# Gated linear attention, squared-ReLU feed-forward, gated per-layer embedding, final norm

A Trainium2 kernel in Tile, and a series of changes to it. Each change is traced through the code, then its result is given.

The kernel takes 512 tokens of width 2048 through a four-head gated linear attention layer, a feed-forward layer in eight chunks of 1024 columns, a gated embedding and a final norm. Large matmuls split each operand into a `hi` and a `lo` float32r part and add three products per step in PSUM, six banks of tag `"mm"` holding projections and two of tag `"at"` holding scores, transposes and sums. Weights stream on the sync queue through `raw`, `whi` and `wlo` slots, while the activations share the 34 slots of tag `"s"` in `spool`. The generators `decay`, `scores` and `outputs` are advanced by `step(bg)` between weight blocks, so attention work is interleaved with projections. Semaphores are generated from the tile accesses, and a tile that finds no free slot waits until an earlier tile of its tag has had its last access.

## The inputs

The reference program's inputs, by name, type and shape:

~~~text
x: float32 [1, 512, 2048]
p: float32 [1, 1, 512, 256]
norm_mix: float32 [1, 2048]
norm_mlp: float32 [1, 2048]
norm_ple: float32 [1, 2048]
norm_final: float32 [2048]
w_up: float32 [1, 2048, 8192]
w_down: float32 [1, 8192, 2048]
w_ple_proj: float32 [1, 256, 2048]
w_ple_gate: float32 [1, 2048, 2048]
gla_w_in: float32 [1, 2048, 6160]
gla_w_gk2: float32 [1, 16, 1024]
gla_b_gk: float32 [1, 1024]
gla_gn: float32 [1, 512]
gla_w_out: float32 [1, 2048, 2048]
hgrn_lb_logits: float32 [1, 2048]
hgrn_w_in: float32 [0, 2048, 8192]
hgrn_gn: float32 [0, 128]
hgrn_w_out: float32 [0, 2048, 2048]
ssm_w_in: float32 [0, 2048, 10304]
ssm_conv_w: float32 [0, 4, 6144]
ssm_conv_b: float32 [0, 6144]
ssm_dt_bias: float32 [0, 64]
ssm_a_log: float32 [0, 64]
ssm_d: float32 [0, 64]
ssm_norm: float32 [0, 4096]
ssm_w_out: float32 [0, 4096, 2048]
~~~

## The kernel

This version passes the check below.

~~~python
from contextlib import ExitStack
import numpy as np
import concourse.bass as bass
import concourse.tile as tile
from concourse import mybir
from concourse._compat import with_exitstack
F32 = mybir.dt.float32
F32R = mybir.dt.float32r
U8 = mybir.dt.uint8
I32 = mybir.dt.int32
AF = mybir.ActivationFunctionType
ALU = mybir.AluOpType
P = 128
T = 512
D = 2048
DFF = 8192
NK = D // P
NTT = T // P
H = 4
DK = 256
DV = 512
RANK = 16
PLE = 256
EPS = 1e-6
QUARTERS = (16, 4, 1)
REGIONS = ((0, 96), (96, 160), (160, 192))
FFC = 1024
NFK = FFC // P
_INS = [
    "x", "p", "norm_mix", "norm_mlp", "norm_ple", "norm_final", "w_up", "w_down",
    "w_ple_proj", "w_ple_gate", "gla_w_in", "gla_w_gk2", "gla_b_gk", "gla_gn", "gla_w_out",
]
def shape_constants():
    ident = np.eye(P, dtype=np.float32)
    restart = np.ones((P, T), np.float32)
    restart[:, ::P] = 0.0
    s = np.arange(P)[:, None]
    masks = []
    for h in QUARTERS:
        m = np.zeros((P, 2, 192), np.float32)
        for i, (a, b) in enumerate(REGIONS):
            blk = np.arange(b - a) // ((3 - i) * h)
            m[:, :, a:b] = ((s // (4 * h) == blk) & (s % (4 * h) // h == i))[:, None, :]
        masks.append(m.reshape(P, -1))
    masks.append(np.tile(np.eye(P, dtype=np.float32), (1, NTT)))
    return ident, restart, np.ascontiguousarray(np.concatenate(masks, axis=1))
@with_exitstack
def trunk_kernel(ctx, tc, a, out):
    nc = tc.nc
    const = ctx.enter_context(tc.tile_pool(name="const", bufs=1))
    wpool = ctx.enter_context(tc.tile_pool(name="wpool", bufs=4))
    spool = ctx.enter_context(tc.tile_pool(name="spool", bufs=34))
    small = ctx.enter_context(tc.tile_pool(name="small", bufs=8))
    scope = ExitStack()
    apool = scope.enter_context(tc.tile_pool(name="apool", bufs=2))
    mm = ctx.enter_context(tc.tile_pool(name="mm", bufs=6, space=bass.MemoryType.PSUM))
    at = ctx.enter_context(tc.tile_pool(name="at", bufs=2, space=bass.MemoryType.PSUM))
    dram = ctx.enter_context(tc.tile_pool(name="dram", bufs=1, space=bass.MemoryType.DRAM))
    def slot(shape, name, dtype=F32):
        return spool.tile(shape, dtype, tag="s", name=name)
    def tiny(shape, name):
        return small.tile(shape, F32, tag="tiny", name=name)
    def bank(name):
        return mm.tile([P, 512], F32, tag="mm", name=name)
    def abank(name):
        return at.tile([P, 512], F32, tag="at", name=name)
    ident = const.tile([P, P], F32, name="ident")
    nc.sync.dma_start(ident, a["c_ident"])
    ones = const.tile([P, P], F32, name="ones")
    nc.vector.memset(ones, 1.0)
    VOFF = {}
    vcols = const.tile([P, 64], F32, name="vcols")
    off = 0
    for n in ("norm_mix", "norm_mlp", "norm_ple", "gla_b_gk", "gla_gn"):
        VOFF[n] = off
        off += a[n].shape[1] // P
    vrows = [const.tile([n, P], F32, name=f"vrows{b}") for b, n in enumerate((16, off - 16))]
    for n in VOFF:
        k = a[n].shape[1] // P
        eng, dst = (nc.scalar, vrows[0]) if n == "norm_mix" else (nc.gpsimd, vrows[1][VOFF[n] - 16:VOFF[n] - 16 + k, :])
        eng.dma_start(dst, a[n].rearrange("o (k p) -> (o k) p", p=P))
    def vec_columns(b):
        n, o = ((16, 0), (off - 16, 16))[b]
        ps = bank(f"ps_vec{b}")
        nc.tensor.transpose(out=ps[:, :n], in_=vrows[b], identity=ident[:n, :n])
        nc.vector.tensor_copy(vcols[:, o:o + n], ps[:, :n])
    def vec(n, k):
        return vcols[:, VOFF[n] + k:VOFF[n] + k + 1]
    restart = const.tile([P, T], F32, name="restart")
    masks = const.tile([P, 384 * len(QUARTERS) + T], U8, name="masks")
    att_diag = const.tile([P, T], F32, name="att_diag")
    xT_d = dram.tile([NK, P, T], F32, name="xT_d")
    gated_d = dram.tile([NK, P, T], F32, name="gated_d")
    def load_w(src, shape, name):
        raw = wpool.tile(shape, F32, tag="raw", name=f"raw_{name}", bufs=3)
        nc.sync.dma_start(raw, src)
        hi = wpool.tile(shape, F32R, tag="whi", name=f"whi_{name}")
        nc.scalar.copy(hi, raw)
        lo = wpool.tile(shape, F32R, tag="wlo", name=f"wlo_{name}")
        nc.vector.tensor_tensor(out=lo, in0=raw, in1=hi.bitcast(F32), op=ALU.subtract)
        return hi, lo
    def w_rows(w, k0, nk, c0, nc_):
        return w[k0 * P:(k0 + nk) * P, c0:c0 + nc_].rearrange("(k p) c -> p k c", p=P)
    def mm3(ps, wa, wb, first, last):
        nc.tensor.matmul(ps, lhsT=wa[0], rhs=wb[0], start=first, stop=False)
        nc.tensor.matmul(ps, lhsT=wa[0], rhs=wb[1], start=False, stop=False)
        nc.tensor.matmul(ps, lhsT=wa[1], rhs=wb[0], start=False, stop=last)
    def hl(t):
        return t[:, 0, :], t[:, 1, :]
    def step(bg):
        if bg is not None:
            next(bg, None)
    def proj_a(w, k0, xs, c0, ncols, evac, bg=None, name="pa"):
        n = len(xs)
        for g in range(ncols // 256):
            pss = [bank(f"ps_{name}{g}_{i}") for i in range(2)]
            for k4 in range(n // 4):
                hi, lo = load_w(w_rows(w, k0 + 4 * k4, 4, c0 + 256 * g, 256), [P, 4, 256], f"{name}{g}_{k4}")
                for kk in range(4):
                    k = 4 * k4 + kk
                    for i in range(2):
                        s = slice(i * P, (i + 1) * P)
                        mm3(pss[i], (hi[:, kk, s], lo[:, kk, s]), hl(xs[k]), k == 0, k == n - 1)
                step(bg)
            for i in range(2):
                evac(2 * g + i, pss[i])
    def proj_b(w, xs, c0, evac, bg=None, name="pb"):
        n = len(xs)
        pss = [bank(f"ps_{name}_{t}") for t in range(NTT)]
        for k2 in range(n // 2):
            hi, lo = load_w(w_rows(w, 2 * k2, 2, c0, 512), [P, 2, 512], f"{name}_{k2}")
            for kk in range(2):
                k = 2 * k2 + kk
                for t in range(NTT):
                    s = slice(t * P, (t + 1) * P)
                    xh, xl = hl(xs[k])
                    mm3(pss[t], (xh[:, s], xl[:, s]), (hi[:, kk, :], lo[:, kk, :]), k == 0, k == n - 1)
            step(bg)
        for t in range(NTT):
            evac(t, pss[t])
    def rstd_of(ssum, n, w, name):
        ms = tiny([P, w], f"ms_{name}")
        nc.vector.tensor_scalar(out=ms, in0=ssum, scalar1=1.0 / n, scalar2=EPS, op0=ALU.mult, op1=ALU.add)
        hb = small.tile([P, w], I32, tag="tiny", name=f"hb_{name}")
        nc.vector.tensor_single_scalar(hb, ms.bitcast(I32), 1, op=ALU.arith_shift_right)
        y = tiny([P, w], f"y0_{name}")
        nc.vector.tensor_scalar(
            out=y.bitcast(I32), in0=hb, scalar1=-1.0, scalar2=float(0x5F3759DF), op0=ALU.mult, op1=ALU.add)
        for i in range(3):
            u = tiny([P, w], f"u{i}_{name}")
            nc.vector.tensor_tensor(out=u, in0=y, in1=y, op=ALU.mult)
            nc.vector.scalar_tensor_tensor(out=u, in0=ms, scalar=-0.5, in1=u, op0=ALU.mult, op1=ALU.mult)
            y2 = tiny([P, w], f"y{i + 1}_{name}")
            nc.vector.scalar_tensor_tensor(out=y2, in0=u, scalar=1.5, in1=y, op0=ALU.add, op1=ALU.mult)
            y = y2
        return y
    def token_sums(sq, name):
        ps = abank(f"ps_ts_{name}")
        for t in range(NTT):
            nc.tensor.matmul(ps[:, t:t + 1], lhsT=sq[:, t * P:(t + 1) * P], rhs=ones[:, :1], start=True, stop=True)
        return ps[:, :NTT]
    def bcast(r, dst, name):
        dg = slot([P, NTT, P], f"dg_{name}")
        nc.vector.tensor_tensor(
            out=dg, in0=ident.unsqueeze(1).broadcast_to([P, NTT, P]),
            in1=r.unsqueeze(2).broadcast_to([P, NTT, P]), op=ALU.mult)
        ps = abank(f"ps_bc_{name}")
        nc.tensor.matmul(ps, lhsT=ones, rhs=dg.rearrange("p a b -> p (a b)"), start=True, stop=True)
        nc.scalar.copy(dst, ps)
    x2 = a["x"].rearrange("o t d -> (o t) d")
    w_in = a["gla_w_in"].rearrange("o k c -> (o k) c")
    rb = const.tile([P, T], F32, name="rb")
    rtok = const.tile([P, NTT], F32, name="rtok")
    ssq = const.tile([P, 8, NTT], F32, name="ssq")
    X = [None] * NK
    def load(shape, name):
        return wpool.tile(shape, F32, tag="ld", name=name, bufs=3)
    xc = [None] * (NK // 2)
    def x_load(cc):
        xc[cc] = load([P, NTT, 256], f"x_{cc}")
        nc.sync.dma_start(xc[cc], x2[:, cc * 256:(cc + 1) * 256].rearrange("(j p) c -> p j c", p=P))
    def x_tile(k):
        ps = abank(f"ps_xT{k}")
        for j in range(NTT):
            nc.tensor.transpose(
                out=ps[:, j * P:(j + 1) * P], in_=xc[k // 2][:, j, (k % 2) * P:(k % 2 + 1) * P], identity=ident)
        if k == 0:
            vec_columns(0)
        xt = slot([P, 2, T], f"X_{k}", F32R)
        nc.scalar.activation(out=xt[:, 0, :], in_=ps, func=AF.Copy, scale=vec("norm_mix", k))
        nc.vector.scalar_tensor_tensor(
            out=xt[:, 1, :], in0=ps, scalar=vec("norm_mix", k), in1=xt[:, 0, :].bitcast(F32),
            op0=ALU.mult, op1=ALU.subtract)
        X[k] = xt
        raw = slot([P, T], f"xr_{k}")
        nc.vector.tensor_copy(raw, ps)
        nc.gpsimd.dma_start(xT_d[k], raw)
    def x_squares(cc):
        junk = slot([P, NTT, 256], f"xsq_{cc}")
        for j in range(NTT):
            nc.scalar.activation(
                out=junk[:, j, :], in_=xc[cc][:, j, :], func=AF.Square, accum_out=ssq[:, cc, j:j + 1])
    q = [None] * H
    k_ = [None] * H
    v = [None] * H
    og = [None] * H
    c_ = [None] * H
    def evac_q(h):
        q[h] = slot([P, 2, T], f"q_{h}")
        def f(i, ps):
            nc.vector.scalar_tensor_tensor(
                out=q[h][:, i, :], in0=ps, scalar=DK ** -0.5, in1=rb, op0=ALU.mult, op1=ALU.mult)
        return f
    def evac_k(h):
        k_[h] = slot([P, 2, T], f"k_{h}")
        def f(i, ps):
            nc.vector.tensor_tensor(out=k_[h][:, i, :], in0=ps, in1=rb, op=ALU.mult)
        return f
    ps_lr = bank("ps_lr")
    pss = [bank(f"ps_qk0_{i}") for i in range(4)]
    wqk = [None] * (NK // 4)
    def qk_weights(k4):
        wqk[k4] = [
            load_w(w_rows(w_in, 4 * k4, 4, 1024 * b, 256), [P, 4, 256], f"qk0_{b}_{k4}") for b in range(2)]
    def low_rank(k):
        wt = ws[k // 8][:, k % 8, :]
        if k:
            nc.tensor.matmul(ps_lr[:96, :], lhsT=wt[:, :96], rhs=X[k][:, 1, :], start=False, stop=False)
        nc.tensor.matmul(ps_lr, lhsT=wt, rhs=X[k][:, 0, :], start=k == 0, stop=k == NK - 1)
        if not k:
            nc.tensor.matmul(ps_lr[:96, :], lhsT=wt[:, :96], rhs=X[k][:, 1, :], start=False, stop=False)
    x_load(0)
    x_tile(0)
    qk_weights(0)
    x_tile(1)
    x_load(1)
    x_squares(0)
    ready = 2
    for k in range(NK):
        if k % 4 == 2 and k < NK - 2:
            qk_weights(k // 4 + 1)
        for i in range(4):
            hi, lo = wqk[k // 4][i // 2]
            s = slice((i % 2) * P, (i % 2 + 1) * P)
            mm3(pss[i], (hi[:, k % 4, s], lo[:, k % 4, s]), hl(X[k]), k == 0, k == NK - 1)
        if k == 0:
            vec_columns(1)
            lr_raw = slot([P, NK, RANK], "lr_raw")
            nc.gpsimd.dma_start(lr_raw, w_in[:, 6144:6160].rearrange("(k p) c -> p k c", p=P))
            ws = []
            for b in range(2):
                t = slot([P, NK // 2, P], f"lr_w{b}", F32R)
                nc.vector.memset(t.bitcast(F32), 0.0)
                nc.vector.tensor_copy(t, t.bitcast(F32))
                src = lr_raw[:, b * 8:(b + 1) * 8, :]
                for o in (0, 32, 64):
                    nc.scalar.copy(t[:, :, o:o + RANK], src)
                nc.vector.tensor_tensor(out=t[:, :, 96:96 + RANK], in0=src, in1=t[:, :, 0:RANK].bitcast(F32), op=ALU.subtract)
                ws.append(t)
        if k > 1:
            low_rank(k - 2)
        for _ in range(2):
            if ready < NK:
                if ready % 2 == 0 and ready // 2 + 1 < NK // 2:
                    x_load(ready // 2 + 1)
                x_tile(ready)
                if ready % 2:
                    x_squares(ready // 2)
                ready += 1
        if k == 2:
            w2_raw = slot([P, 1024], "w2_raw")
            nc.gpsimd.memset(w2_raw, 0.0)
            for b in (0, 32, 64, 96):
                nc.gpsimd.dma_start(w2_raw[b:b + RANK, :], a["gla_w_gk2"].rearrange("o r c -> (o r) c"))
            W2 = slot([P, 1024], "W2", F32R)
            nc.scalar.copy(W2, w2_raw)
            nc.vector.tensor_tensor(out=W2[64:96, :], in0=w2_raw[64:96, :], in1=W2[64:96, :].bitcast(F32), op=ALU.subtract)
            nc.gpsimd.dma_start(restart, a["c_restart"])
            nc.gpsimd.memset(att_diag, 0.0)
            nm = a["c_masks"].shape[1]
            for o in range(0, nm, 1024):
                w = min(1024, nm - o)
                mf = slot([P, w], f"mask_f{o}")
                nc.gpsimd.dma_start(mf, a["c_masks"][:, o:o + w])
                nc.gpsimd.tensor_copy(masks[:, o:o + w], mf)
        if k == NK - 4:
            ssum = tiny([P, NTT], "ssum_x")
            nc.vector.tensor_reduce(out=ssum, in_=ssq.rearrange("p c j -> p j c"), axis=mybir.AxisListType.X, op=ALU.add)
            r = rstd_of(ssum, D, NTT, "x")
            nc.vector.tensor_copy(rtok, r)
            bcast(rtok, rb, "x")
    low_rank(NK - 2)
    low_rank(NK - 1)
    fq, fk = evac_q(0), evac_k(0)
    lrs = slot([P, T], "lrs")
    nc.vector.tensor_tensor(out=lrs, in0=ps_lr, in1=rb, op=ALU.mult)
    L = slot([P, T], "L", F32R)
    nc.scalar.copy(L, lrs)
    nc.vector.tensor_tensor(out=L[32:64, :], in0=lrs[32:64, :], in1=L[32:64, :].bitcast(F32), op=ALU.subtract)
    for i in range(2):
        fq(i, pss[i])
    for i in range(2):
        fk(i, pss[2 + i])
    def decay(h):
        yield
        av = slot([P, 2, T], f"za_{h}")
        mn = slot([P, 2, T], f"zm_{h}")
        for d in range(2):
            f = 2 * h + d
            ps = bank(f"ps_z{h}_{d}")
            nc.tensor.matmul(ps, lhsT=W2[:, f * P:(f + 1) * P], rhs=L, start=True, stop=True)
            nc.scalar.activation(out=av[:, d, :], in_=ps, func=AF.Abs, bias=vec("gla_b_gk", f))
            nc.vector.tensor_scalar(
                out=mn[:, d, :], in0=ps, scalar1=vec("gla_b_gk", f), scalar2=0.0, op0=ALU.add, op1=ALU.min)
        yield
        nc.scalar.activation(out=av, in_=av, func=AF.Exp, scale=-1.0)
        nc.scalar.activation(out=av, in_=av, func=AF.Ln, bias=1.0)
        nc.vector.tensor_tensor(out=mn, in0=mn, in1=av, op=ALU.subtract)
        yield
        c_[h] = slot([P, 2, T], f"c_{h}")
        for d in range(2):
            nc.vector.tensor_tensor_scan(
                out=c_[h][:, d, :], data0=restart, data1=mn[:, d, :], initial=0.0, op0=ALU.mult, op1=ALU.add)
        yield
    AH = [None] * 3
    def scores(h):
        c, qq, kk = c_[h], q[h], k_[h]
        e = slot([P, 2, T], f"e64_{h}")
        c2 = c.rearrange("p d (j two t) -> p (d j) two t", two=2, t=64)
        k2 = kk.rearrange("p d (j two t) -> p (d j) two t", two=2, t=64)
        q2 = qq.rearrange("p d (j two t) -> p (d j) two t", two=2, t=64)
        e2 = e.rearrange("p two (g t) -> p two g t", t=64)
        ref = c2[:, :, 0, 63:64].broadcast_to([P, 8, 64])
        nc.vector.tensor_tensor(out=e2[:, 0], in0=ref, in1=c2[:, :, 0, :], op=ALU.subtract)
        nc.vector.tensor_tensor(out=e2[:, 1], in0=c2[:, :, 1, :], in1=ref, op=ALU.subtract)
        nc.scalar.activation(out=e, in_=e, func=AF.Exp, scale=1.0 / 16)
        nc.vector.tensor_tensor(out=e2[:, 0], in0=k2[:, :, 0, :], in1=e2[:, 0], op=ALU.mult)
        nc.vector.tensor_tensor(out=e2[:, 1], in0=q2[:, :, 1, :], in1=e2[:, 1], op=ALU.mult)
        yield
        ps = abank(f"ps_l64_{h}")
        for j in range(NTT):
            for d in range(2):
                nc.tensor.matmul(
                    ps[:64, j * 64:(j + 1) * 64], lhsT=e2[:, 0, d * NTT + j], rhs=e2[:, 1, d * NTT + j],
                    start=d == 0, stop=d == 1)
        def put64():
            nc.vector.tensor_copy(
                att_diag.rearrange("p (j t) -> p j t", t=P)[:64, :, 64:],
                ps[:64, :256].rearrange("p (j t) -> p j t", t=64))
        def make(n):
            g = 4 * n
            kt = kk
            c4 = c.rearrange("p d (b f t) -> p (d b) f t", f=4, t=n)
            nb = 2 * T // g
            if n > 1:
                kt = slot([P, 2, T], f"kt_{h}_{n}")
                nc.vector.tensor_tensor(
                    out=kt.rearrange("p d (b t) -> p (d b) t", t=n),
                    in0=c.rearrange("p d (b t) -> p (d b) t", t=n)[:, :, n - 1:n].broadcast_to([P, 4 * nb, n]),
                    in1=c.rearrange("p d (b t) -> p (d b) t", t=n), op=ALU.subtract)
                nc.scalar.activation(out=kt, in_=kt, func=AF.Exp, scale=1.0 / 16)
                nc.vector.tensor_tensor(out=kt, in0=kk, in1=kt, op=ALU.mult)
            qt = apool.tile([P, 2, NTT, 192], F32, tag="qt", name=f"qt_{h}_{n}")
            def region(i):
                a, b = REGIONS[i]
                return qt.rearrange("p d j x -> p (d j) x")[:, :, a:b].rearrange(
                    "p g (b f t) -> p g b f t", f=3 - i, t=n)
            def later(x, i):
                return x.rearrange("p d (g b f t) -> p (d g) b f t", g=NTT, f=4, t=n)[:, :, :, i + 1:, :]
            for i in range(3):
                ref = c.rearrange("p d (g b f t) -> p (d g) b f t", g=NTT, f=4, t=n)[:, :, :, i:i + 1, n - 1:n]
                nc.vector.tensor_tensor(
                    out=region(i), in0=later(c, i), in1=ref.broadcast_to([P, 8, P // g, 3 - i, n]), op=ALU.subtract)
            nc.scalar.activation(out=qt, in_=qt, func=AF.Exp, scale=1.0 / 16)
            for i in range(3):
                nc.vector.tensor_tensor(out=region(i), in0=later(qq, i), in1=region(i), op=ALU.mult)
            return kt, qt
        def use(n, kt, qt):
            pss = [abank(f"ps_l{n}_{h}_{b}") for b in range(2)]
            for j in range(NTT):
                for d in range(2):
                    nc.tensor.matmul(
                        pss[j // 2][:, (j % 2) * 192:(j % 2 + 1) * 192], lhsT=kt[:, d, j * P:(j + 1) * P],
                        rhs=qt[:, d, j, :], start=d == 0, stop=d == 1)
            return pss
        def put(n, pss):
            m0 = 384 * QUARTERS.index(n)
            for b in range(2):
                for i, (x, y) in enumerate(REGIONS):
                    def cut(t):
                        return t.rearrange("p (g x) -> p g x", g=2)[:, :, x:y].rearrange(
                            "p g (b f t) -> p g b f t", f=3 - i, t=n)
                    nc.vector.copy_predicated(
                        out=att_diag[:, b * 256:(b + 1) * 256].rearrange(
                            "p (g b f t) -> p g b f t", g=2, f=4, t=n)[:, :, :, i + 1:, :],
                        mask=cut(masks[:, m0:m0 + 384]), data=cut(pss[b][:, :384]))
        made = make(QUARTERS[0])
        yield
        put64()
        yield
        for x, n in enumerate(QUARTERS):
            pss = use(n, *made)
            yield
            put(n, pss)
            if x < 2:
                made = make(QUARTERS[x + 1])
            yield
        pr = slot([P, 2, T], f"pr_{h}")
        nc.vector.tensor_tensor(out=pr, in0=qq, in1=kk, op=ALU.mult)
        nc.vector.tensor_tensor(out=pr[:, 0, :], in0=pr[:, 0, :], in1=pr[:, 1, :], op=ALU.add)
        yield
        psd = abank(f"ps_diag_{h}")
        nc.tensor.matmul(psd, lhsT=ones, rhs=pr[:, 0, :], start=True, stop=True)
        eq = slot([P, 2, T], f"eq_{h}")
        nc.scalar.activation(out=eq, in_=c, func=AF.Exp, scale=1.0 / 16)
        ek = slot([P, 2, T], f"ek_{h}")
        c3 = c.rearrange("p d (j t) -> p (d j) t", t=P)
        nc.vector.tensor_tensor(
            out=ek.rearrange("p d (j t) -> p (d j) t", t=P), in0=c3[:, :, P - 1:P].broadcast_to([P, 8, P]), in1=c3,
            op=ALU.subtract)
        nc.scalar.activation(out=ek, in_=ek, func=AF.Exp, scale=1.0 / 16)
        etot = tiny([P, 2, NTT], f"etot_{h}")
        nc.vector.tensor_copy(etot, eq.rearrange("p d (j t) -> p d j t", t=P)[:, :, :, P - 1])
        yield
        nc.vector.copy_predicated(out=att_diag, mask=masks[:, 384 * len(QUARTERS):], data=psd)
        nc.vector.tensor_tensor(out=eq, in0=qq, in1=eq, op=ALU.mult)
        nc.vector.tensor_tensor(out=ek, in0=kk, in1=ek, op=ALU.mult)
        yield
        pa, pb = abank(f"ps_off0_{h}"), abank(f"ps_off1_{h}")
        def off(dst, sj, t0, nt):
            for d in range(2):
                nc.tensor.matmul(
                    dst, lhsT=ek[:, d, sj * P:(sj + 1) * P], rhs=eq[:, d, t0 * P:(t0 + nt) * P],
                    start=d == 0, stop=d == 1)
        off(pa[:, 0:128], 0, 1, 1)
        off(pa[:, 384:512], 2, 3, 1)
        for d in range(2):
            nc.vector.tensor_scalar_mul(eq[:, d, 3 * P:], eq[:, d, 3 * P:], etot[:, d, 2:3])
            nc.vector.tensor_scalar_mul(ek[:, d, :P], ek[:, d, :P], etot[:, d, 1:2])
        yield
        off(pa[:, 128:384], 0, 2, 2)
        off(pb[:, 0:256], 1, 2, 2)
        yield
        parts = (
            (0, ((att_diag[:, 0:128], 0), (pa[:, 0:384], 128))),
            (1, ((att_diag[:, 128:256], 0), (pb[:, 0:256], 128))),
            (2, ((att_diag[:, 256:384], 0), (pa[:, 384:512], 128))),
        )
        for j, srcs in parts:
            AH[j] = slot([P, 2, T - j * P], f"AH_{h}_{j}", F32R)
            for s, o in srcs:
                w = s.shape[1]
                nc.scalar.copy(AH[j][:, 0, o:o + w], s)
                nc.vector.tensor_tensor(
                    out=AH[j][:, 1, o:o + w], in0=s, in1=AH[j][:, 0, o:o + w].bitcast(F32), op=ALU.subtract)
        yield
    G = [None] * H
    def evac_v(h):
        v[h] = [None] * NTT
        def f(t, ps):
            r = rtok[:, t:t + 1]
            if t == NTT - 1:
                vt = slot([P, DV], f"v_{h}_{t}")
                nc.scalar.activation(out=vt, in_=ps, func=AF.Copy, scale=r)
            else:
                vt = slot([P, 2, DV], f"v_{h}_{t}", F32R)
                nc.scalar.activation(out=vt[:, 0, :], in_=ps, func=AF.Copy, scale=r)
                nc.vector.scalar_tensor_tensor(
                    out=vt[:, 1, :], in0=ps, scalar=r, in1=vt[:, 0, :].bitcast(F32), op0=ALU.mult, op1=ALU.subtract)
            v[h][t] = vt
        return f
    def evac_og(h):
        G[h] = [slot([P, 2, T], f"og_{h}_{b}") for b in range(2)]
        def f(i, ps):
            g = G[h][i // 2]
            nc.vector.tensor_tensor(out=g[:, i % 2, :], in0=ps, in1=rb, op=ALU.mult)
            if i % 2:
                sg = slot([P, 2, T], f"sg_{h}_{i // 2}")
                nc.scalar.activation(out=sg, in_=g, func=AF.Sigmoid)
                for b in range(2):
                    nc.vector.scalar_tensor_tensor(
                        out=g[:, b, :], in0=sg[:, b, :], scalar=vec("gla_gn", i - 1 + b), in1=g[:, b, :],
                        op0=ALU.mult, op1=ALU.mult)
        return f
    GH = [None] * NK
    def load_gated(i):
        raw = load([P, T], f"gr_{i}")
        nc.gpsimd.dma_start(raw, gated_d[i])
        split_gated(i, raw)
    def split_gated(i, src):
        t = slot([P, 2, T], f"GH_{i}", F32R)
        nc.scalar.copy(t[:, 0, :], src)
        nc.vector.tensor_tensor(out=t[:, 1, :], in0=src, in1=t[:, 0, :].bitcast(F32), op=ALU.subtract)
        GH[i] = t
    def outputs(h):
        acc = slot([P, T], f"oacc_{h}")
        ys = [slot([P, 2, T], f"y_{h}_{b}") for b in range(2)]
        for i in range(4):
            ps = bank(f"ps_o{h}_{i}")
            s = slice(i * P, (i + 1) * P)
            for j in range(3):
                mm3(ps[:, j * P:], (v[h][j][:, 0, s], v[h][j][:, 1, s]), hl(AH[j]), j == 0, False)
            nc.tensor.matmul(ps[:, 3 * P:], lhsT=v[h][3][:, s], rhs=att_diag[:, 3 * P:], start=False, stop=True)
            if i == 0:
                nc.scalar.activation(out=acc, in_=ps, func=AF.Square)
            else:
                sq = slot([P, T], f"osq_{h}_{i}")
                nc.scalar.activation(out=sq, in_=ps, func=AF.Square)
                nc.vector.tensor_tensor(out=acc, in0=acc, in1=sq, op=ALU.add)
            nc.vector.tensor_tensor(out=ys[i // 2][:, i % 2, :], in0=ps, in1=G[h][i // 2][:, i % 2, :], op=ALU.mult)
            yield
        r = rstd_of(token_sums(acc, f"o{h}"), DV, NTT, f"o{h}")
        yield
        ro = slot([P, T], f"ro_{h}")
        bcast(r, ro, f"o{h}")
        yield
        for i in range(4):
            y = ys[i // 2][:, i % 2, :]
            nc.vector.tensor_tensor(out=y, in0=y, in1=ro, op=ALU.mult)
            if h < H - 1:
                nc.gpsimd.dma_start(gated_d[4 * h + i], y)
            else:
                split_gated(4 * h + i, y)
        yield
    def chain(*gens):
        for g in gens:
            if g is not None:
                yield from g
    def drain(g):
        for _ in g:
            pass
    for h in range(H):
        if h:
            bg = chain(outputs(h - 1), decay(h))
            proj_a(w_in, 0, X, 256 * h, 256, evac_q(h), bg, f"q{h}_")
            proj_a(w_in, 0, X, 1024 + 256 * h, 256, evac_k(h), bg, f"k{h}_")
            drain(bg)
            bg = scores(h)
        else:
            bg = chain(decay(h), scores(h))
        proj_b(w_in, X, 2048 + 512 * h, evac_v(h), bg, f"v{h}")
        proj_a(w_in, 0, X, 4096 + 512 * h, 512, evac_og(h), bg, f"og{h}_")
        drain(bg)
    bg = outputs(H - 1)
    for i in range(12):
        load_gated(i)
        step(bg)
    drain(bg)
    scope.close()
    tpool = ctx.enter_context(tc.tile_pool(name="tpool", bufs=6))
    def temp(name):
        return tpool.tile([P, T], F32, tag="t", name=name)
    h1 = [slot([P, 2, T], f"h_{i}") for i in range(NK // 2)]
    def h_of(i):
        return h1[i // 2][:, i % 2, :]
    U = [None] * NK
    acc2 = const.tile([P, T], F32, name="acc2")
    def gain_split(i, norm, first):
        t = slot([P, 2, T], f"U_{norm}_{i}", F32R)
        nc.scalar.activation(out=t[:, 0, :], in_=h_of(i), func=AF.Copy, scale=vec(norm, i))
        nc.vector.scalar_tensor_tensor(
            out=t[:, 1, :], in0=h_of(i), scalar=vec(norm, i), in1=t[:, 0, :].bitcast(F32),
            op0=ALU.mult, op1=ALU.subtract)
        U[i] = t
        if first:
            nc.scalar.activation(out=acc2, in_=h_of(i), func=AF.Square)
        else:
            sq = temp(f"sq_{norm}_{i}")
            nc.scalar.activation(out=sq, in_=h_of(i), func=AF.Square)
            nc.vector.tensor_tensor(out=acc2, in0=acc2, in1=sq, op=ALU.add)
    def evac_out(i, ps):
        xr = load([P, T], f"xres_{i}")
        nc.gpsimd.dma_start(xr, xT_d[i])
        nc.vector.tensor_tensor(out=h_of(i), in0=ps, in1=xr, op=ALU.add)
        gain_split(i, "norm_mlp", i == 0)
    w_out = a["gla_w_out"].rearrange("o k c -> (o k) c")
    proj_a(w_out, 0, GH, 0, D, evac_out, None, "wo")
    r2 = const.tile([P, T], F32, name="r2")
    bcast(rstd_of(token_sums(acc2, "mlp"), D, NTT, "mlp"), r2, "mlp")
    w_up = a["w_up"].rearrange("o k c -> (o k) c")
    w_dn = a["w_down"].rearrange("o k c -> (o k) c")
    UM = U
    U = [None] * NK
    for c in range(DFF // FFC):
        S = [None] * NFK
        def evac_up(i, ps):
            z = temp(f"z_{c}_{i}")
            nc.vector.scalar_tensor_tensor(out=z, in0=ps, scalar=0.0, in1=r2, op0=ALU.max, op1=ALU.mult)
            nc.scalar.activation(out=z, in_=z, func=AF.Square)
            t = slot([P, 2, T], f"S_{c}_{i}", F32R)
            nc.scalar.copy(t[:, 0, :], z)
            nc.vector.tensor_tensor(out=t[:, 1, :], in0=z, in1=t[:, 0, :].bitcast(F32), op=ALU.subtract)
            S[i] = t
        proj_a(w_up, 0, UM, FFC * c, FFC, evac_up, None, f"up{c}_")
        def evac_dn(i, ps):
            nc.vector.tensor_tensor(out=h_of(i), in0=h_of(i), in1=ps, op=ALU.add)
            if c == DFF // FFC - 1:
                gain_split(i, "norm_ple", i == 0)
        proj_a(w_dn, NFK * c, S, 0, D, evac_dn, None, f"dn{c}_")
    r3 = const.tile([P, NTT], F32, name="r3")
    nc.vector.tensor_copy(r3, rstd_of(token_sums(acc2, "ple"), D, NTT, "ple"))
    p_raw = slot([P, NTT, PLE], "p_raw")
    nc.gpsimd.dma_start(p_raw, a["p"].rearrange("l o (j p) c -> p (l o j) c", p=P))
    PT = []
    for k in range(PLE // P):
        ps = abank(f"ps_pT{k}")
        for j in range(NTT):
            nc.tensor.transpose(out=ps[:, j * P:(j + 1) * P], in_=p_raw[:, j, k * P:(k + 1) * P], identity=ident)
        t = slot([P, 2, T], f"PT_{k}", F32R)
        nc.scalar.copy(t[:, 0, :], ps)
        nc.vector.tensor_tensor(out=t[:, 1, :], in0=ps, in1=t[:, 0, :].bitcast(F32), op=ALU.subtract)
        PT.append(t)
    nf = [slot([P, 1024], f"nf_{b}") for b in range(2)]
    for b in range(2):
        nc.gpsimd.dma_start(
            nf[b], a["norm_final"][b * 1024:(b + 1) * 1024].rearrange("(o d) -> o d", o=1).broadcast_to([P, 1024]))
    w_pp = a["w_ple_proj"].rearrange("o k c -> (o k) c")
    w_pg = a["w_ple_gate"].rearrange("o k c -> (o k) c")
    hn = [[slot([P, 1024], f"hn_{t}_{b}") for b in range(2)] for t in range(NTT)]
    ssf = const.tile([P, NTT, 5], F32, name="ssf")
    GROUPS = ((0, 512), (512, 512), (1024, 512), (1536, 256), (1792, 256))
    def embed_weights(c0, w, gi):
        raw = load([P, 2, w], f"raw_wp{gi}")
        nc.sync.dma_start(raw, w_rows(w_pp, 0, 2, c0, w))
        hi = slot([P, 2, w], f"wph{gi}", F32R)
        nc.scalar.copy(hi, raw)
        lo = slot([P, 2, w], f"wpl{gi}", F32R)
        nc.vector.tensor_tensor(out=lo, in0=raw, in1=hi.bitcast(F32), op=ALU.subtract)
        return hi, lo
    def embed(t, gi, wp):
        c0, w = GROUPS[gi]
        ts_ = slice(t * P, (t + 1) * P)
        pp = abank(f"ps_ple{t}_{gi}")
        ph = abank(f"ps_h{t}_{gi}") if w == 512 else pp[:, w:]
        for k in range(2):
            mm3(pp[:, :w], (PT[k][:, 0, ts_], PT[k][:, 1, ts_]), (wp[0][:, k, :], wp[1][:, k, :]), k == 0, k == 1)
        for j in range(w // P):
            nc.tensor.transpose(out=ph[:, j * P:(j + 1) * P], in_=h_of(c0 // P + j)[:, ts_], identity=ident)
        return pp[:, :w], ph[:, :w]
    def finish(t, gi, psg, pp, ph):
        c0, w = GROUPS[gi]
        sg = temp(f"gate{t}_{gi}")
        nc.scalar.activation(out=sg[:, :w], in_=psg[:, :w], func=AF.Sigmoid, scale=r3[:, t:t + 1])
        nc.vector.tensor_tensor(out=sg[:, :w], in0=sg[:, :w], in1=pp, op=ALU.mult)
        d = hn[t][c0 // 1024][:, c0 % 1024:c0 % 1024 + w]
        nc.vector.tensor_tensor(out=d, in0=sg[:, :w], in1=ph, op=ALU.add)
        nc.scalar.activation(out=sg[:, :w], in_=d, func=AF.Square, accum_out=ssf[:, t, gi:gi + 1])
        nc.vector.tensor_tensor(out=d, in0=d, in1=nf[c0 // 1024][:, c0 % 1024:c0 % 1024 + w], op=ALU.mult)
    for gi, (c0, w) in enumerate(GROUPS):
        nk = 1024 // w
        wp = embed_weights(c0, w, gi)
        if gi < len(GROUPS) - 1:
            pss = [bank(f"ps_g{gi}_{t}") for t in range(NTT)]
            for kb in range(NK // nk):
                hi, lo = load_w(w_rows(w_pg, nk * kb, nk, c0, w), [P, nk, w], f"wg{gi}_{kb}")
                for kk in range(nk):
                    k = nk * kb + kk
                    for t in range(NTT):
                        s = slice(t * P, (t + 1) * P)
                        mm3(pss[t][:, :w], (U[k][:, 0, s], U[k][:, 1, s]), (hi[:, kk, :], lo[:, kk, :]),
                            k == 0, k == NK - 1)
            for t in range(NTT):
                finish(t, gi, pss[t], *embed(t, gi, wp))
        else:
            wl = [load_w(w_rows(w_pg, nk * kb, nk, c0, w), [P, nk, w], f"wg{gi}_{kb}") for kb in range(NK // nk)]
            for t in range(NTT):
                s = slice(t * P, (t + 1) * P)
                pp, ph = embed(t, gi, wp)
                ps = bank(f"ps_g{gi}_{t}")
                for k in range(NK):
                    hi, lo = wl[k // nk]
                    mm3(ps[:, :w], (U[k][:, 0, s], U[k][:, 1, s]), (hi[:, k % nk, :], lo[:, k % nk, :]),
                        k == 0, k == NK - 1)
                finish(t, gi, ps, pp, ph)
                ssum = tiny([P, 1], f"ssf_{t}")
                nc.vector.tensor_reduce(out=ssum, in_=ssf[:, t:t + 1, :], axis=mybir.AxisListType.X, op=ALU.add)
                r = rstd_of(ssum, D, 1, f"f{t}")
                for b in range(4):
                    d = hn[t][b // 2][:, (b % 2) * 512:(b % 2 + 1) * 512]
                    if b % 2:
                        nc.scalar.activation(out=d, in_=d, func=AF.Copy, scale=r)
                    else:
                        nc.vector.tensor_scalar_mul(d, d, r)
                    nc.sync.dma_start(out[t * P:(t + 1) * P, b * 512:(b + 1) * 512], d)
def kernel(**inputs):
    import concourse.bacc as _bacc
    import concourse.tile as _tile
    from concourse.bass_utils import run_bass_kernel_spmd as _run
    nc = _bacc.Bacc("TRN2", target_bir_lowering=False, num_devices=1, dynamic_dma_scratch_size=4096)
    arrays, aps = {}, {}
    def give(name, arr):
        arr = np.ascontiguousarray(arr)
        arrays[f"in_{name}"] = arr
        aps[name] = nc.dram_tensor(
            f"in_{name}", arr.shape, mybir.dt.from_np(arr.dtype), kind="ExternalInput").ap()
    for name in _INS:
        give(name, inputs[name])
    for name, arr in zip(("c_ident", "c_restart", "c_masks"), shape_constants()):
        give(name, arr)
    out = nc.dram_tensor("out_0", (T, D), F32, kind="ExternalOutput").ap()
    with _tile.TileContext(nc) as tc:
        trunk_kernel(tc, aps, out)
    r = _run(nc, [arrays], core_ids=[0])
    return r.results[0]["out_0"].reshape(1, T, D)
~~~

## The check

Each version is built for the chip and then run in the instruction-level simulator with its race detector on. The run must end, and the outputs must be finite and agree with the reference within bounds. A version can fail by a data race (a PSUM bank conflict among them), a semaphore race, a deadlock, NaN or inf, wrong values, a read of memory that it has not written, or a refusal by the build. The simulator fills memory that was never written with NaN and refuses most reads of bytes that still belong to an earlier tile. Tile gives a tile its slot at its first write; tiles of one tag take their slots in the order in which the code first writes them, while other ready work may be reordered; a deadlock over slots is found when the kernel is built.

## Change 1, to the kernel above

~~~diff
--- before.py
+++ after.py
@@ -89,6 +89,9 @@
     restart = const.tile([P, T], F32, name="restart")
     masks = const.tile([P, 384 * len(QUARTERS) + T], U8, name="masks")
     att_diag = const.tile([P, T], F32, name="att_diag")
+    warm = bank("ps_warm")
+    for _ in range(9):
+        nc.tensor.matmul(warm[:, :P], lhsT=ones, rhs=ones, start=True, stop=True)
     xT_d = dram.tile([NK, P, T], F32, name="xT_d")
     gated_d = dram.tile([NK, P, T], F32, name="gated_d")
     def load_w(src, shape, name):
@@ -237,7 +240,7 @@
     x_squares(0)
     ready = 2
     for k in range(NK):
-        if k % 4 == 2 and k < NK - 2:
+        if k % 4 == 1 and k < NK - 3:
             qk_weights(k // 4 + 1)
         for i in range(4):
             hi, lo = wqk[k // 4][i // 2]
@@ -336,6 +339,7 @@
         nc.scalar.activation(out=e, in_=e, func=AF.Exp, scale=1.0 / 16)
         nc.vector.tensor_tensor(out=e2[:, 0], in0=k2[:, :, 0, :], in1=e2[:, 0], op=ALU.mult)
         nc.vector.tensor_tensor(out=e2[:, 1], in0=q2[:, :, 1, :], in1=e2[:, 1], op=ALU.mult)
+        yield
         yield
         ps = abank(f"ps_l64_{h}")
         for j in range(NTT):
~~~

The change issues nine matmuls of `ones` into a new `mm` bank `ps_warm`, calls `qk_weights` for the next block one `k` earlier, and adds a second `yield` after the first part of `scores`. Two things are to be checked: whether the four `whi` and `wlo` slots come free for each earlier `qk_weights` call, and whether the shifted steps of `scores` leave an order of first writes that `spool`'s 34 slots can serve.

`qk_weights` still runs for blocks 1, 2 and 3, now at `k` = 1, 5 and 9, and each call takes two of four `whi` and two of four `wlo` slots. Block 1 takes the pair that block 0 left unused. Block 2 needs block 0's pair, last read by `mm3` at `k` = 3; block 3 needs block 1's, last read at `k` = 7. Those matmuls read `X` tiles built earlier and wait for no later weight, so the slots come free. `ps_warm` has no reader, so its `mm` slot is released after the ninth matmul.

The empty step moves `scores` by one `step(bg)`, but first writes in tag `"s"` keep their order: for `h` > 0 they are `e`, two `kt`, four `v`, `pr`, `eq`, `ek`, `og`, `sg`, three `AH`, `og`, `sg`. `X`, `W2`, `L`, `q`, `k_` and `c_` hold 21 slots. Four `v`, three `AH`, two `og` and one `sg` make 31 of 34, with `eq` and `ek` last read by the `off` matmuls before `AH`. For `h` = 0 the `AH` writes come last, with at most 30 live.

Verdict: it passes the check.

Result: the version passed the check.

## Change 2, to the kernel above

~~~diff
--- before.py
+++ after.py
@@ -169,9 +169,9 @@
         nc.scalar.copy(dst, ps)
     x2 = a["x"].rearrange("o t d -> (o t) d")
     w_in = a["gla_w_in"].rearrange("o k c -> (o k) c")
-    rb = const.tile([P, T], F32, name="rb")
-    rtok = const.tile([P, NTT], F32, name="rtok")
-    ssq = const.tile([P, 8, NTT], F32, name="ssq")
+    rb = apool.tile([P, T], F32, name="rb")
+    rtok = apool.tile([P, NTT], F32, name="rtok")
+    ssq = apool.tile([P, 8, NTT], F32, name="ssq")
     X = [None] * NK
     def load(shape, name):
         return wpool.tile(shape, F32, tag="ld", name=name, bufs=3)
~~~

The change allocates `rb`, `rtok` and `ssq` from `apool`, which has two buffers per tag and is closed by `scope.close()`, instead of from `const`. Two things are to be checked: whether every read of `rb`, `rtok` and `ssq` is issued before `scope.close()`, and whether `apool` with two slots for each of these tags still fits in SBUF beside the other open pools.

`ssq` is read by the `tensor_reduce` at `k == NK - 4`. `rtok` is read by `bcast` and `evac_v`, and `rb` by `lrs`, `evac_q`, `evac_k` and `evac_og`. The last of these belong to head 3, and `scope.close()` comes after `drain(bg)` of `outputs(H - 1)`. Every read is therefore issued while `apool` is open.

The Trainium skill, page "SBUF — State Buffer", gives 224 KiB per partition on trn2, less a reserve for DMA descriptors; `dynamic_dma_scratch_size=4096` makes that 4 KiB, leaving 220. `const` without the three tiles is 12 KiB. `wpool` is 12 for `raw`, 16 each for `whi` and `wlo` and 12 for `ld`: 56. `spool` is 34 × 4 = 136, and `small` is 8 × 32 B = 0.25. That sums to 204.25, so `apool` can have at most 15.75 KiB.

With `bufs=2`, `apool` needs 12 for `qt`, 4 for `rb`, 0.0625 for `rtok` padded to 32 B, and 0.25 for `ssq`: 16.3125 KiB. The doubled `rb` overruns the space, and `apool` cannot be placed.

Verdict: the build refuses it.

Result: the version was refused by the build.

~~~text
ValueError: Not enough space for pool "apool" with 16.3125 kb per partition, max_allocated=0 in MemoryType.SB. There was 15.59375 kb per partition left
  Pool allocated at kernel.py:55
  line 702, in kernel: trunk_kernel(tc, aps, out)
~~~

## Change 3, to the kernel above

~~~diff
--- before.py
+++ after.py
@@ -360,7 +360,7 @@
                     in1=c.rearrange("p d (b t) -> p (d b) t", t=n), op=ALU.subtract)
                 nc.scalar.activation(out=kt, in_=kt, func=AF.Exp, scale=1.0 / 16)
                 nc.vector.tensor_tensor(out=kt, in0=kk, in1=kt, op=ALU.mult)
-            qt = apool.tile([P, 2, NTT, 192], F32, tag="qt", name=f"qt_{h}_{n}")
+            qt = spool.tile([P, 2, NTT, 192], F32, tag="qt", name=f"qt_{h}_{n}", bufs=2)
             def region(i):
                 a, b = REGIONS[i]
                 return qt.rearrange("p d j x -> p (d j) x")[:, :, a:b].rearrange(
@@ -584,7 +584,7 @@
     for c in range(DFF // FFC):
         S = [None] * NFK
         def evac_up(i, ps):
-            z = temp(f"z_{c}_{i}")
+            z = slot([P, T], f"z_{c}_{i}")
             nc.vector.scalar_tensor_tensor(out=z, in0=ps, scalar=0.0, in1=r2, op0=ALU.max, op1=ALU.mult)
             nc.scalar.activation(out=z, in_=z, func=AF.Square)
             t = slot([P, 2, T], f"S_{c}_{i}", F32R)
~~~

The change takes `qt` from `spool` under its own two-buffer tag instead of from `apool`, and takes `z` in `evac_up` from the shared `spool` tag `"s"` instead of from `tpool`. Two things are to be checked: whether the 34 `"s"` slots hold `h1`, `UM`, `S` and `z` together, and whether `spool` with the `qt` slots fits in SBUF beside `tpool` once that pool is opened.

In the feed-forward loop `h1` holds 8 slots of tag `"s"` and `UM` 16. `evac_up` first writes `z`, then `S[i]`, and `z` is last read by the subtraction into `t[:, 1, :]`. At `i` = 7 the live tiles are 24 + 7 + `z` + `S[7]` = 33 of 34. In the next chunk, later `S` tiles wait for the down-projection matmuls of the chunk before, and those wait for no `z`. The first place holds.

`spool` is entered in `ctx`, so its slots last to the end of the kernel. Tag `"s"` takes 34 × 4 = 136 KiB per partition. `qt` is 2 × 4 × 192 × 4 = 6144 B, and two slots add 12, which makes 148. `const` is 14.16, `wpool` 56 and `small` 0.25, so 218.4 KiB are taken. `apool` has no tile left, so `scope.close()` returns nothing.

`tpool` still serves `sq` in `gain_split` and `sg` in `finish`, so its tag `"t"` asks for 6 × 2 = 12 KiB. The sum of 230.4 exceeds a partition's 224 KiB, and `tpool` cannot be placed.

Verdict: the build refuses it.

Result: the version was refused by the build.

~~~text
ValueError: Not enough space for pool "tpool" with 12 kb per partition, max_allocated=0 in MemoryType.SB. There was 1.4375 kb per partition left
  Pool allocated at kernel.py:550
  line 702, in kernel: trunk_kernel(tc, aps, out)
~~~

## Change 4, to the kernel above

~~~diff
--- before.py
+++ after.py
@@ -49,7 +49,7 @@
     nc = tc.nc
     const = ctx.enter_context(tc.tile_pool(name="const", bufs=1))
     wpool = ctx.enter_context(tc.tile_pool(name="wpool", bufs=4))
-    spool = ctx.enter_context(tc.tile_pool(name="spool", bufs=34))
+    spool = ctx.enter_context(tc.tile_pool(name="spool", bufs=31))
     small = ctx.enter_context(tc.tile_pool(name="small", bufs=8))
     scope = ExitStack()
     apool = scope.enter_context(tc.tile_pool(name="apool", bufs=2))
~~~

The change lowers the buffer count of `spool` from 34 to 31 and leaves every tile that draws on it as it was. Two things are to be checked: whether the tiles of `h1`, `UM` and `S` that are live together in the feed-forward loop fit in 31 slots, and whether `h1`, `U`, `PT`, `nf`, `hn` and the `embed_weights` tiles fit in them during the gate stage.

Every `"s"` tile takes one slot. In chunk `c` = 0, `h1` holds 8, needed into the gate stage, and `UM` holds 16, read by every `w_up` projection to `c` = 7. `evac_up` for `i` = 0 to 6 adds seven `S` tiles: 8 + 16 + 7 = 31. The write `nc.scalar.copy(t[:, 0, :], z)` for `S[7]` needs a 32nd slot.

`S[0]` to `S[6]` are released only after group 7 of `proj_a(w_dn, ...)`. Each group accumulates all eight `S` tiles in two banks, and `evac_dn` frees those after the matmul on `S[7]`. Groups 0, 1 and 2 fill the six `mm` banks, and group 3 finds none. So `S[7]` waits for a slot, the slot for group 7, group 7 for a bank, and the bank for `S[7]`: a deadlock.

The gate stage is overfull too. `h1`, `U`, `PT`, `nf` and the two `embed_weights` tiles take 30, `hn[0][0]` makes 31, and `hn[1][0]` is needed before `embed(3, 0)` can finish with `h1[0]`. Those first writes come after `S[7]` in the tag, so `S[7]` is met first.

Verdict: it deadlocks.

Result: the version deadlocked.

~~~text
DeadlockException: Deadlock detected!
Tile raw_wp3_15250 (needed by I-15251, InstDMACopy from kernel.py::624) is waiting for a slot of tag 'ld' of pool 'wpool' (bufs=3); all of that tag's slots are held by raw_wp0_14284, raw_wp1_14606, raw_wp2_14928.
[cut]
~~~

## Change 5, to the kernel above

This one passes the check and is taken as given; a later change starts from it.

~~~diff
--- before.py
+++ after.py
@@ -360,7 +360,7 @@
                     in1=c.rearrange("p d (b t) -> p (d b) t", t=n), op=ALU.subtract)
                 nc.scalar.activation(out=kt, in_=kt, func=AF.Exp, scale=1.0 / 16)
                 nc.vector.tensor_tensor(out=kt, in0=kk, in1=kt, op=ALU.mult)
-            qt = apool.tile([P, 2, NTT, 192], F32, tag="qt", name=f"qt_{h}_{n}")
+            qt = apool.tile([P, 2, NTT, 192], F32, tag="qt", name=f"qt_{h}_{n}", bufs=2)
             def region(i):
                 a, b = REGIONS[i]
                 return qt.rearrange("p d j x -> p (d j) x")[:, :, a:b].rearrange(
~~~

## Change 6, to the kernel above

~~~diff
--- before.py
+++ after.py
@@ -74,7 +74,7 @@
     for n in ("norm_mix", "norm_mlp", "norm_ple", "gla_b_gk", "gla_gn"):
         VOFF[n] = off
         off += a[n].shape[1] // P
-    vrows = [const.tile([n, P], F32, name=f"vrows{b}") for b, n in enumerate((16, off - 16))]
+    vrows = [apool.tile([n, P], F32, name=f"vrows{b}") for b, n in enumerate((16, off - 16))]
     for n in VOFF:
         k = a[n].shape[1] // P
         eng, dst = (nc.scalar, vrows[0]) if n == "norm_mix" else (nc.gpsimd, vrows[1][VOFF[n] - 16:VOFF[n] - 16 + k, :])
@@ -86,11 +86,15 @@
         nc.vector.tensor_copy(vcols[:, o:o + n], ps[:, :n])
     def vec(n, k):
         return vcols[:, VOFF[n] + k:VOFF[n] + k + 1]
-    restart = const.tile([P, T], F32, name="restart")
-    masks = const.tile([P, 384 * len(QUARTERS) + T], U8, name="masks")
-    att_diag = const.tile([P, T], F32, name="att_diag")
+    restart = apool.tile([P, T], F32, name="restart")
+    masks = apool.tile([P, 384 * len(QUARTERS) + T], U8, name="masks")
+    att_diag = apool.tile([P, T], F32, name="att_diag")
+    warm = bank("ps_warm")
+    for _ in range(9):
+        nc.tensor.matmul(warm[:, :P], lhsT=ones, rhs=ones, start=True, stop=True)
     xT_d = dram.tile([NK, P, T], F32, name="xT_d")
     gated_d = dram.tile([NK, P, T], F32, name="gated_d")
+    up_d = dram.tile([DFF // P, P, T], F32, name="up_d")
     def load_w(src, shape, name):
         raw = wpool.tile(shape, F32, tag="raw", name=f"raw_{name}", bufs=3)
         nc.sync.dma_start(raw, src)
~~~

The change moves `vrows`, `restart`, `masks` and `att_diag` from `const` to `apool`, adds nine matmuls into a bank `ps_warm`, and declares a DRAM tile `up_d` that no code uses. Two things are to be checked: whether all accesses to the moved tiles are issued before `scope.close()`, and whether `apool`, with two buffers per tag, fits in SBUF beside the other pools.

`vrows` is last read by `vec_columns(1)` at `k == 0`, and `restart` by the scan in `decay(3)`. `masks` is last read by `copy_predicated` in `scores(3)`. `att_diag` is last read in the loop over `i` of `outputs(H - 1)`, as `rhs=att_diag[:, 3 * P:]`, and `drain(bg)` of that generator stands above `scope.close()`. All accesses are issued while `apool` is open. `ps_warm` is a PSUM bank without a reader and `up_d` lies in DRAM, so neither takes SBUF.

Per partition, `const` keeps `ident`, `ones`, `vcols`, `rb`, `rtok`, `ssq`, `acc2`, `r2`, `r3` and `ssf`: 7.53 KiB. `wpool` takes 56, `spool` 34 × 4 = 136 and `small` 0.25, for a sum of 199.78.

`apool` is opened with `bufs=2`, so every moved tile counts twice: `vrows0` and `vrows1` 2 KiB together, `restart` 4, `masks` 2 × 1664 B = 3.25, `att_diag` 4. With 12 for `qt` that is 25.25, and the total is 225.03 KiB. The Trainium skill, page "SBUF — State Buffer", gives 224 KiB before the DMA reserve, so `apool` does not fit.

Verdict: the build refuses it.

Result: the version was refused by the build.

~~~text
ValueError: Not enough space for pool "apool" with 25.25 kb per partition, max_allocated=0 in MemoryType.SB. There was 20.0625 kb per partition left
  Pool allocated at kernel.py:55
  line 706, in kernel: trunk_kernel(tc, aps, out)
~~~

## Change 7, on top of change 5

~~~diff
--- before.py
+++ after.py
@@ -49,10 +49,8 @@
     nc = tc.nc
     const = ctx.enter_context(tc.tile_pool(name="const", bufs=1))
     wpool = ctx.enter_context(tc.tile_pool(name="wpool", bufs=4))
-    spool = ctx.enter_context(tc.tile_pool(name="spool", bufs=34))
+    spool = ctx.enter_context(tc.tile_pool(name="spool", bufs=31))
     small = ctx.enter_context(tc.tile_pool(name="small", bufs=8))
-    scope = ExitStack()
-    apool = scope.enter_context(tc.tile_pool(name="apool", bufs=2))
     mm = ctx.enter_context(tc.tile_pool(name="mm", bufs=6, space=bass.MemoryType.PSUM))
     at = ctx.enter_context(tc.tile_pool(name="at", bufs=2, space=bass.MemoryType.PSUM))
     dram = ctx.enter_context(tc.tile_pool(name="dram", bufs=1, space=bass.MemoryType.DRAM))
@@ -360,7 +358,7 @@
                     in1=c.rearrange("p d (b t) -> p (d b) t", t=n), op=ALU.subtract)
                 nc.scalar.activation(out=kt, in_=kt, func=AF.Exp, scale=1.0 / 16)
                 nc.vector.tensor_tensor(out=kt, in0=kk, in1=kt, op=ALU.mult)
-            qt = apool.tile([P, 2, NTT, 192], F32, tag="qt", name=f"qt_{h}_{n}", bufs=2)
+            qt = spool.tile([P, 2, NTT, 192], F32, tag="qt", name=f"qt_{h}_{n}", bufs=2)
             def region(i):
                 a, b = REGIONS[i]
                 return qt.rearrange("p d j x -> p (d j) x")[:, :, a:b].rearrange(
@@ -546,10 +544,6 @@
         load_gated(i)
         step(bg)
     drain(bg)
-    scope.close()
-    tpool = ctx.enter_context(tc.tile_pool(name="tpool", bufs=6))
-    def temp(name):
-        return tpool.tile([P, T], F32, tag="t", name=name)
     h1 = [slot([P, 2, T], f"h_{i}") for i in range(NK // 2)]
     def h_of(i):
         return h1[i // 2][:, i % 2, :]
@@ -565,7 +559,7 @@
         if first:
             nc.scalar.activation(out=acc2, in_=h_of(i), func=AF.Square)
         else:
-            sq = temp(f"sq_{norm}_{i}")
+            sq = slot([P, T], f"sq_{norm}_{i}")
             nc.scalar.activation(out=sq, in_=h_of(i), func=AF.Square)
             nc.vector.tensor_tensor(out=acc2, in0=acc2, in1=sq, op=ALU.add)
     def evac_out(i, ps):
@@ -584,7 +578,7 @@
     for c in range(DFF // FFC):
         S = [None] * NFK
         def evac_up(i, ps):
-            z = temp(f"z_{c}_{i}")
+            z = slot([P, T], f"z_{c}_{i}")
             nc.vector.scalar_tensor_tensor(out=z, in0=ps, scalar=0.0, in1=r2, op0=ALU.max, op1=ALU.mult)
             nc.scalar.activation(out=z, in_=z, func=AF.Square)
             t = slot([P, 2, T], f"S_{c}_{i}", F32R)
@@ -639,7 +633,7 @@
         return pp[:, :w], ph[:, :w]
     def finish(t, gi, psg, pp, ph):
         c0, w = GROUPS[gi]
-        sg = temp(f"gate{t}_{gi}")
+        sg = slot([P, 512], f"gate{t}_{gi}")
         nc.scalar.activation(out=sg[:, :w], in_=psg[:, :w], func=AF.Sigmoid, scale=r3[:, t:t + 1])
         nc.vector.tensor_tensor(out=sg[:, :w], in0=sg[:, :w], in1=pp, op=ALU.mult)
         d = hn[t][c0 // 1024][:, c0 % 1024:c0 % 1024 + w]
~~~

The change removes `apool` and `tpool`, gives `qt` its own two-buffer tag in `spool`, draws the former `temp` tiles from tag `"s"`, and lowers `spool` to 31 buffers. Two things are to be checked: whether 31 slots hold `h1`, `UM`, `S` and `z` together in the feed-forward loop, and whether they hold `h1`, `U`, `PT`, `nf`, `hn`, the `embed_weights` tiles and `sg` in the gate stage.

In chunk `c` = 0, `h1` holds 8 slots of tag `"s"` and `UM` 16, which later chunks still read. `evac_up` first writes `z`, then `S[i]`, and each `z` is released after the subtraction into `t[:, 1, :]`. After `i` = 5 there are six `S` tiles: 30 slots. `z` for `i` = 6 takes the 31st, and `nc.scalar.copy(t[:, 0, :], z)` needs a 32nd for `S[6]`.

That `z` cannot leave before `S[6]` is written. `S[0]` to `S[5]` leave only after group 7 of `proj_a(w_dn, ...)`. No group can finish without `S[6]`, so no `evac_dn` frees a bank. The up-projection bank of `i` = 7 also stays, since its `z` follows `S[6]` in the tag. With six `mm` slots, group 7 never starts. `S[6]` waits for a slot, every slot for `S[6]`: a deadlock.

The gate stage is short as well: `h1`, `U`, `PT`, `nf` and two `embed_weights` tiles make 30, `sg` 31, and `hn[0][0]` needs a 32nd while `sg` is its input. It comes later in the tag, so `S[6]` is met first.

Verdict: it deadlocks.

Result: the version deadlocked.

~~~text
DeadlockException: Deadlock detected!
Tile raw_wp3_15243 (needed by I-15244, InstDMACopy from kernel.py::618) is waiting for a slot of tag 'ld' of pool 'wpool' (bufs=3); all of that tag's slots are held by raw_wp0_14277, raw_wp1_14599, raw_wp2_14921.
[cut]
~~~
